# A change to a kernel

A Trainium2 kernel in Tile. Each change is traced through the code before it is run; then its result is given, and at the end why.

## The inputs

From the reference program:

~~~python
D_MODEL = 1024
BATCH = 1
SEQ = 256
DEPTH = 2
HEAD_DIM = 64
ROT_DIM = HEAD_DIM // 4
ROPE_THETA = 500000.0
QBLK = 128
DILATED_GROUPS = ((128, 1), (512, 4), (2048, 16))
A_HEADS_PER_GROUP = 2
A_HEADS = A_HEADS_PER_GROUP * len(DILATED_GROUPS)
B_HEADS = 4
IDX_HEADS = 4
IDX_DIM = 64
DSA_TOPK = 256
C_HEADS = 4
D_HEADS = 4
N_BRANCH = 4
D_FF = 2816
LN_EPS = 1e-5
DEEPNORM_ALPHA = (2 * DEPTH) ** 0.25
DEEPNORM_BETA = (8 * DEPTH) ** -0.25
A_QKV_W = 3 * A_HEADS * HEAD_DIM
B_QKV_W = 3 * B_HEADS * HEAD_DIM
IDX_Q_W = IDX_HEADS * IDX_DIM
IDX_K_W = IDX_DIM
IDX_W_W = IDX_HEADS
C_QKV_W = 3 * C_HEADS * HEAD_DIM
D_QKV_W = 3 * D_HEADS * HEAD_DIM
FG_W = D_HEADS
GATE_W = N_BRANCH * D_MODEL
OFF_B = A_QKV_W
OFF_IQ = OFF_B + B_QKV_W
OFF_IK = OFF_IQ + IDX_Q_W
OFF_IW = OFF_IK + IDX_K_W
OFF_C = OFF_IW + IDX_W_W
OFF_D = OFF_C + C_QKV_W
OFF_FG = OFF_D + D_QKV_W
OFF_GATE = OFF_FG + FG_W
N_IN = OFF_GATE + GATE_W
F32 = jnp.float32
~~~

The reference program's inputs, by name, type and shape:

~~~text
x: float32 [1, 256, 1024]
c: float32 [1, 1024]
ada_w: float32 [2, 1024, 9216]
ada_b: float32 [2, 9216]
ln_g: float32 [2, 3, 1024]
ln_b: float32 [2, 3, 1024]
ffn_w_in: float32 [2, 2, 1024, 5632]
ffn_w_out: float32 [2, 2, 2816, 1024]
mix_w_in: float32 [2, 1024, 7880]
mix_b_gate: float32 [2, 4096]
mix_b_forget: float32 [2, 4]
mix_w_branch: float32 [2, 896, 1024]
mix_w_out: float32 [2, 1024, 1024]
~~~

## The kernel

This version passes the check below. Parts that the changes do not touch are left out, as marked.

~~~python
import math
from contextlib import ExitStack
import numpy as np
import concourse.bass as bass
import concourse.tile as tile
from concourse import mybir
# ... lines 7 to 12 stand in the diff
D = 1024
T = 256
DEPTH = 2
DFF = 2816
NF = DFF // 128
KT = D // 128
HD = 64
ROT = 16
THETA = 500000.0
# ... lines 22 to 29 stand in the diff
CQ, CK, CV = C0, C0 + 256, C0 + 512
# ... lines 31 to 46 stand in the diff
    c[:, C_ID:C_ID + 128] = np.eye(128)
    c[:, C_ONE:C_ONE + 128] = 1.0
    c[:, C_Q:C_Q + 128] = 0.25
    c[:, C_SUF:C_SUF + 128] = (i[:, None] >= i[None, :])
    c[:, C_FOX:C_FOX + 128] = -(i[:, None] <= i[None, :]).astype(np.float32)
    c[:, C_FOX + 128:C_FOX + 256] = -1.0
    half = ROT // 2
    inv = np.float32(THETA) ** (-(np.arange(half, dtype=np.float32) * np.float32(2.0 / ROT)))
    ang = np.arange(T, dtype=np.float32)[:, None] * inv[None, :].astype(np.float32)
    cos, sin = np.cos(ang.astype(np.float64)).T, np.sin(ang.astype(np.float64)).T
    ct, st = np.ones((128, T)), np.zeros((128, T))
    for b in (0, 64):
        ct[b:b + 8], ct[b + 8:b + 16] = cos, cos
# ... lines 60 to 79 stand in the diff
    wp = ctx.enter_context(tc.tile_pool(name="wp", bufs=3))
    ap_ = ctx.enter_context(tc.tile_pool(name="ap", bufs=2))
    sp = ctx.enter_context(tc.tile_pool(name="sp", bufs=2))
    mp = ctx.enter_context(tc.tile_pool(name="mp", bufs=1))
    pacc = ctx.enter_context(tc.tile_pool(name="pacc", bufs=4, space=PSUM))
    pmm = ctx.enter_context(tc.tile_pool(name="pmm", bufs=2, space=PSUM))
    ptp = ctx.enter_context(tc.tile_pool(name="ptp", bufs=2, space=PSUM))
    def acc_bank():
        return pacc.tile([P, 512], F32, tag="acc", name="acc")
    def mm_bank():
# ... lines 90 to 134 stand in the diff
            return hi[:, off:off + w], lo[:, off:off + w]
        return get
    def split_mm(ps, w, xh, xl, start, stop, w_stationary=True):
        wh, wl = w
        if w_stationary:
            nc.tensor.matmul(ps, lhsT=wh, rhs=xh, start=start, stop=False)
            nc.tensor.matmul(ps, lhsT=wh, rhs=xl, start=False, stop=False)
            nc.tensor.matmul(ps, lhsT=wl, rhs=xh, start=False, stop=stop)
        else:
# ... lines 144 to 211 stand in the diff
    def next_mod(i, nxt):
        st = mods[nxt]
        gd = ap_.tile([P, KT], F32, tag="gd", bufs=2, name="gd")
        bd = ap_.tile([P, KT], F32, tag="bd", bufs=2, name="bd")
        nc.vector.tensor_mul(gd, gcol_sb[:, i], st["scale"])
        nc.vector.tensor_mul(bd, bcol_sb[:, i], st["scale"])
        nc.vector.tensor_add(bd, bd, st["shift"])
        return gd, bd
    def residual(t, rt, accs, G, g, b, u, gdbd, final):
        r = rt[:, t]
        st6 = sp.tile([P, 2, 6], F32, tag="st6", name="st6")
        for h in range(2):
            hs = slice(h * 512, (h + 1) * 512)
            nc.vector.tensor_tensor(r[:, hs], accs[h], G[:, hs], op=ALU.mult)
            nc.vector.scalar_tensor_tensor(r[:, hs], xt[t][:, hs], ALPHA, r[:, hs], op0=ALU.mult, op1=ALU.add)
            nc.vector.bn_stats(st6[:, h], r[:, hs])
        mv = sp.tile([P, 2], F32, tag="mvar", name="mvar")
        nc.vector.bn_aggr(mv, st6)
# ... lines 230 to 263 stand in the diff
        def hidden(f):
            w = load(w_in[fi, f].rearrange("p a b -> p (a b)"), 2048)
            ps = mm_bank()
            for g in range(2):
# ... lines 268 to 278 stand in the diff
            nc.vector.tensor_sub(hl, h, hh.bitcast(F32))
            hs_[f] = (hh, hl)
        def wo(j):
# ... lines 282 to 319 stand in the diff
        def proj(src, n):
            w = load(src.rearrange("p a b -> p (a b)"), KT * n * 128)
            ps = mm_bank()
            for j in range(n):
                for kt in range(KT):
                    split_mm(ps[:, j * 256:(j + 1) * 256], w(kt * n * 128 + j * 128, 128),
                             uh[:, kt, :], ul[:, kt, :], kt == 0, kt == KT - 1)
            return [ps[:, j * 256:(j + 1) * 256] for j in range(n)]
# ... lines 328 to 335 stand in the diff
            nc.gpsimd.tensor_tensor(q, q, t3, op=ALU.add)
            return q
        def plain(ps, scale, name):
            q = mp.tile([P, T], F32, tag="qk", bufs=QB, name=name)
            nc.scalar.activation(q, ps, AF.Copy, scale=scale)
            return q
        V = mp.tile([P, 2, 1152], F32, tag="V", bufs=1, name="V")
        wf = mp.tile([P, 2, 8], F32, tag="wf", bufs=1, name="wf")
        def vproj(srcs, width, cols, extra=0):
            pss = [mm_bank() for _ in range(2)]
            for hf in range(2):
                w = load(srcs[hf].rearrange("p a b -> p (a b)"), 4 * width)
                for t in range(2):
                    for k in range(4):
                        kt = hf * 4 + k
                        split_mm(pss[t][:, :width], w(k * width, width), uh[:, kt, t * 128:(t + 1) * 128],
                                 ul[:, kt, t * 128:(t + 1) * 128], kt == 0, kt == KT - 1, w_stationary=False)
            for t in range(2):
                if extra:
                    nc.scalar.copy(wf[:, t], pss[t][:, :extra])
                nc.scalar.copy(V[:, t, cols:cols + width - extra], pss[t][:, extra:width])
        def vh(br, h, t):
            o = {"B": 0, "C": 256, "D": 512, "A": 768}[br] + h * 64
            return V[:, t, o:o + 64]
        def hd(tiles, h):
            return tiles[h // 2][64 * (h % 2):64 * (h % 2) + 64]
        def scores(ps, q, k, cols=(0, 128)):
            nc.tensor.matmul(ps[:, cols[0]:cols[0] + 128], lhsT=q[:, 0:128], rhs=k[:, 0:128], start=True, stop=True)
            nc.tensor.matmul(ps[:, cols[1]:cols[1] + 256], lhsT=q[:, 128:256], rhs=k, start=True, stop=True)
        def transposed(p0, p1):
            ps = tp_bank()
            nc.tensor.transpose(ps[:, 0:128], p0, ident)
# ... lines 368 to 389 stand in the diff
                init = 3.0e38
                for j, (ps, mask, c) in enumerate(lst):
                    m = mn[:, 2 * t + j:2 * t + j + 1]
                    nc.vector.tensor_tensor_reduce(s_out[:, c], ps, mask, 1.0, init, ALU.add, ALU.min, accum_out=m)
                    init = m
                nc.scalar.activation(s_out[:, cols], s_out[:, cols], AF.Exp, bias=init, scale=-1.0, accum_out=su[:, t:t + 1])
            nc.vector.reciprocal(su, su)
            for t, (lst, cols) in enumerate(parts):
                nc.vector.tensor_scalar(s_out[:, cols], s_out[:, cols], su[:, t:t + 1], None, op0=ALU.mult)
# ... lines 399 to 407 stand in the diff
        isc = mp.tile([P, 384], F32, tag="isc", bufs=1, name="isc")
        for h in range(4):
            ps = acc_bank()
            scores(ps, hd(iq, h), ik[64 * (h % 2):64 * (h % 2) + 64])
            rel = sp.tile([P, 384], F32, tag="p", bufs=3, name="rel")
            nc.scalar.activation(rel, ps[:, :384], AF.Relu)
            for t, c in enumerate((slice(0, 128), slice(128, 384))):
                w = wf[:, t, h:h + 1]
                if h == 0:
# ... lines 417 to 454 stand in the diff
                p = sp.tile([P, 1152], F32, tag="pa", bufs=1, name="pa")
                ps0 = acc_bank()
                ps1 = acc_bank()
                ps2 = acc_bank()
                dst = [(ps1, 0), (ps1, 256), (ps2, 0)]
                for g in range(3):
                    q, k = hd(qa, g * 2 + h), hd(ka, g * 2 + h)
# ... lines 462 to 483 stand in the diff
        merged = mp.tile([P, KT, T], F32, tag="big8", bufs=3, name="merged")
        mh = ml = None
        tg = {}
        def gates(bi, prs):
# ... lines 488 to 494 stand in the diff
                tg[bi, pr] = t
        KO = {0: (0, 1), 1: (1, 2), 2: (3, 2), 3: (5, 2)}
        def branch(bi, last):
            b = BR_ORDER[bi]
            k0, nk = KO[b]
            src = mbrA[l] if b == 0 else mbr[l, b - 1]
            w = load(src.rearrange("p a b -> p (a b)"), nk * D)
            for pr in range(4):
# ... lines 503 to 512 left out
                else:
                    nc.vector.scalar_tensor_tensor(t, t, 1.0, ps, op0=ALU.add, op1=ALU.mult)
                    eng = nc.vector if last else nc.gpsimd
                    eng.tensor_tensor(mg, mg, t, op=ALU.add)
                if last:
# ... lines 518 to 520 left out
                    nc.vector.scalar_tensor_tensor(lslice, mg, 0.5, hslice.bitcast(F32), op0=ALU.mult, op1=ALU.subtract)
        gates(0, range(4))
        step()
        branch(0, False)
        zm = mp.tile([P, 2048], F32, tag="big8", bufs=3, name="zm")[:, :1544]
        e = mp.tile([P, 2048], F32, tag="big8", bufs=3, name="e")[:, :1544]
        for h in range(4):
            ps = acc_bank()
# ... lines 529 to 535 stand in the diff
        nc.scalar.activation(e, zm, AF.Abs)
        nc.scalar.activation(e, e, AF.Exp, scale=-1.0)
        nc.scalar.activation(e, e, AF.Ln, bias=1.0)
        nc.vector.scalar_tensor_tensor(e, zm, 0.0, e, op0=ALU.max, op1=ALU.add)
        lf = sp.tile([P, 8], F32, tag="lf", bufs=1, name="lf")
# ... lines 541 to 547 stand in the diff
                nc.tensor.matmul(ps[:, 0:256], lhsT=suf, rhs=m0, start=True, stop=False)
                nc.tensor.matmul(ps[:, 128:256], lhsT=ones, rhs=m1, start=False, stop=True)
                nc.tensor.matmul(ps[:, 256:384], lhsT=suf, rhs=m1, start=True, stop=True)
# ... lines 551 to 564 stand in the diff
                    nc.gpsimd.tensor_scalar(lb[:, t], ones, lf[:, 4 * t + h:4 * t + h + 1], None, op0=ALU.mult)
                ps = acc_bank()
                q, k = hd(dq, h), hd(dk, h)
                nc.tensor.matmul(ps[:, 0:128], lhsT=q[:, 0:128], rhs=k[:, 0:128], start=True, stop=False)
                nc.tensor.matmul(ps[:, 0:128], lhsT=lb[:, 0], rhs=fox[:, 0:128], start=False, stop=True)
# ... lines 570 to 577 stand in the diff
        branch(2, False)
        gates(3, range(4))
        while steps:
            step()
        mh = mp.tile([P, KT, T], F32R, tag="big8", bufs=3, name="mh")
        ml = mp.tile([P, KT, T], F32R, tag="big8", bufs=3, name="ml")
        branch(3, True)
        accs = [acc_bank() for _ in range(4)]
        ws = []
        for c in range(4):
            w = load(mwo[l, c].rearrange("p a b -> p (a b)"), 2048)
            ws.append(w)
            if c < 2:
                for kk in range(2):
                    kt = 2 * c + kk
                    for t in range(2):
# ... lines 594 to 599 stand in the diff
        gdbd = next_mod(i, nxt)
        for t in range(2):
            for h in range(2):
                for c in (2, 3):
                    for kk in range(2):
                        kt = 2 * c + kk
                        split_mm(accs[t * 2 + h], ws[c](kk * D + h * 512, 512), mh[:, kt, t * 128:(t + 1) * 128],
# ... lines 607 to 636 stand in the diff
    r = {}
# ... lines 638 to 646 stand in the diff
    r["ln_g"] = A(ln_g.reshape(L * 3, D))
# ... lines 648 to 653 stand in the diff
    r["mik"] = A(np.concatenate([ik, ik], axis=-1))
    r["mpair"] = A(np.stack([np.concatenate([mi[..., a:a + 128], mi[..., b:b + 128]], axis=-1) for a, b in PAIRS], axis=1))
    v0 = np.concatenate([mi[..., IW0:IW0 + 4], mi[..., FG0:FG0 + 4], mi[..., BV:BV + 256], mi[..., CV:CV + 128]], axis=-1)
    r["mv0"] = A(v0.reshape(L, 128, 2, 4, 392).transpose(0, 2, 1, 3, 4))
    v1 = mi[..., AV:AV + 384]
    v2 = np.concatenate([mi[..., CV + 128:CV + 256], mi[..., DV:DV + 256]], axis=-1)
    r["mv12"] = A(np.stack([v1, v2], axis=1).reshape(L, 2, 128, 2, 4, 384).transpose(0, 1, 3, 2, 4, 5))
    r["mbrA"] = A(mix_w_branch[:, :128].reshape(L, 128, 1, D))
    r["mbr"] = A(mix_w_branch[:, 128:].reshape(L, 3, 2, 128, D).transpose(0, 1, 3, 2, 4))
# ... lines 663 to 669 stand in the diff
    from concourse.bass_utils import run_bass_kernel_spmd as _run
    ins = _layout(**{k: np.asarray(v) for k, v in inputs.items()})
# ... lines 672 to 681 left out
~~~

## The check

Each version is built for the chip and then run in the instruction-level simulator with its race detector on. The run must end, and the outputs must be finite and agree with the reference within bounds. A version can fail by a data race, a semaphore race, a deadlock, NaN or inf, wrong values, a read of memory that it has not written, or a refusal by the build. The simulator fills memory that was never written with NaN and refuses most reads of bytes that still belong to an earlier tile. Tile gives a tile its slot at its first write; tiles of one tag take their slots in the order in which the code first writes them, while other ready work may be reordered; a deadlock over slots is found when the kernel is built. The race detector takes semaphore waits and drains, with what follows from them, as order. Queue order serves between TensorE's matmuls and transposes, except in the row-tile case below; on another engine it does not order a compute instruction's write after an earlier compute instruction's read, whatever the distance. It also counts as data races, when nothing orders them, two engines on one PSUM bank and 32-partition quadrant, reads included; two matmuls from different row tiles of one tiling mode into one bank and quadrant; and two Pool instructions in which different Q7 cores both read or both write the same 16 partitions, the cores being counted from each operand's start partition. A wait on an engine's compute instruction covers its earlier compute instructions. Most reads of SBUF or PSUM bytes last written under another tensor's name are refused, padding included.

## Change 1, to the kernel above

~~~diff
--- before.py
+++ after.py
@@ -7,6 +7,7 @@
 from concourse._compat import with_exitstack
 F32 = mybir.dt.float32
 F32R = mybir.dt.float32r
+BF16 = mybir.dt.bfloat16
 AF = mybir.ActivationFunctionType
 ALU = mybir.AluOpType
 PSUM = bass.MemoryType.PSUM
@@ -22,8 +23,8 @@
 ALPHA = (2 * DEPTH) ** 0.25
 EPS = 1e-5
 TOPK = 64
-BIG = 1e30
-SENT = -3.0e38
+BIG = 2.0 ** 100
+SENT = -2.0 ** 127
 A0, B0, IQ0, IK0, IW0, C0, D0, FG0, G0 = 0, 1152, 1920, 2176, 2240, 2244, 3012, 3780, 3784
 AQ, AK, AV = A0, A0 + 384, A0 + 768
 BQ, BK, BV = B0, B0 + 256, B0 + 512
@@ -31,16 +32,20 @@
 DQ, DK, DV = D0, D0 + 256, D0 + 512
 PAIRS = [(IQ0, IQ0 + 128), (BQ, BQ + 128), (BK, BK + 128), (AQ, AQ + 128), (AQ + 256, AK),
          (AK + 128, AK + 256), (CQ, CQ + 128), (CK, CK + 128), (DQ, DQ + 128), (DK, DK + 128)]
-BR_ORDER = (1, 0, 2, 3)
+BR_ORDER = (0, 1, 2, 3)
 for _b in BR_ORDER:
     for _m in range(0, 8, 2):
         PAIRS.append((G0 + _b * D + _m * 128, G0 + _b * D + _m * 128 + 128))
 NQK = 10
 C_ID, C_ONE, C_Q, C_SUF, C_FOX = 0, 128, 256, 384, 512
 C_CQ, C_SQ, C_CK, C_SK = 768, 1024, 1280, 1536
-C_MC, C_MT, C_MA = 1792, 2176, 2560
-C_END = 2560 + 1152
-WB, QB = 4, 16
+C_END = 1792
+C_MC, C_MT, C_MA = 0, 384, 768
+M_END = 768 + 1152
+RB, WB, QB = 5, 6, 15
+HP = 300
+F0 = 4
+TG = 4
 def _consts():
     c = np.zeros((128, C_END), np.float32)
     i = np.arange(128)
@@ -60,20 +65,21 @@
         st[b:b + 8], st[b + 8:b + 16] = sin, -sin
     c[:, C_CQ:C_CQ + 256], c[:, C_SQ:C_SQ + 256] = -0.125 * ct, -0.125 * st
     c[:, C_CK:C_CK + 256], c[:, C_SK:C_SK + 256] = ct, st
+    m = np.zeros((128, M_END), np.float32)
     q0, q1, k = i[:, None], i[:, None] + 128, np.arange(256)[None, :]
     bad = lambda ok: np.where(ok, 0.0, BIG)
-    c[:, C_MC:C_MC + 128] = bad(k[:, :128] <= q0)
-    c[:, C_MC + 128:C_MC + 384] = bad(k <= q1)
-    c[:, C_MT:C_MT + 256] = -bad(i[:, None] < np.arange(256)[None, :])
-    c[:, C_MT + 256:C_MT + 384] = -bad(i[:, None] < i[None, :])
+    m[:, C_MC:C_MC + 128] = bad(k[:, :128] <= q0)
+    m[:, C_MC + 128:C_MC + 384] = bad(k <= q1)
+    m[:, C_MT:C_MT + 256] = -bad(i[:, None] < np.arange(256)[None, :])
+    m[:, C_MT + 256:C_MT + 384] = -bad(i[:, None] < i[None, :])
     rules = [lambda d: (d >= 0) & (d <= 128), lambda d: (d >= 0) & (d % 4 == 0), lambda d: (d >= 0) & (d % 16 == 0)]
     for g, rule in enumerate(rules):
-        c[:, C_MA + g * 128:C_MA + g * 128 + 128] = bad(rule(q0 - k[:, :128]))
-        c[:, C_MA + 384 + g * 256:C_MA + 384 + g * 256 + 256] = bad(rule(q1 - k))
-    return c
+        m[:, C_MA + g * 128:C_MA + g * 128 + 128] = bad(rule(q0 - k[:, :128]))
+        m[:, C_MA + 384 + g * 256:C_MA + 384 + g * 256 + 256] = bad(rule(q1 - k))
+    return c, m
 @with_exitstack
-def trunk(ctx: ExitStack, tc: tile.TileContext, x, xT, cT, ada0, ada, ada_b, gcol, bcol, ln_g, ln_b,
-          w_in, w_out, mik, mpair, mv0, mv12, mbrA, mbr, mwo, bgate, bforget, consts, out):
+def trunk(ctx: ExitStack, tc: tile.TileContext, x, xT, cT, crow, ada0, adac, adag, adab, w_in0, ada_b, gcol, bcol, ln_g, ln_b,
+          w_in, w_out, mik, mpair, mv0, mv12, mbrA, mbr, mwo, bgate, bforget, consts, masks, out):
     nc = tc.nc
     P = 128
     cp = ctx.enter_context(tc.tile_pool(name="cp", bufs=1))
@@ -90,45 +96,55 @@
         return pmm.tile([P, 512], F32, tag="mm", name="mm")
     def tp_bank():
         return ptp.tile([P, 512], F32, tag="tp", name="tp")
+    cond_row = cp.tile([P, D], F32, name="cond_row")
+    nc.scalar.dma_start(cond_row, crow.partition_broadcast(P))
+    adab_sb = cp.tile([P, DEPTH * 3, 2, KT], F32, name="adab")
+    nc.scalar.dma_start(adab_sb, adab)
+    cond = cp.tile([P, KT], F32, name="cond")
+    nc.scalar.dma_start(cond, cT)
+    def silu(v, n, tag):
+        t = sp.tile([P, n], F32, tag=tag, bufs=1, name="sg")
+        nc.scalar.activation(t, v, AF.Tanh, scale=0.5)
+        nc.vector.scalar_tensor_tensor(v, t, 1.0, v, op0=ALU.add, op1=ALU.mult)
+        nc.vector.tensor_scalar(v, v, 0.5, None, op0=ALU.mult)
+    silu(cond_row, D, "pa")
+    nc.gpsimd.tensor_scalar(adab_sb[:, :, 1], adab_sb[:, :, 1], 1.0, None, op0=ALU.add)
     cs = cp.tile([P, C_END], F32, name="cs")
-    cT_sb = cp.tile([P, KT], F32, name="cT")
-    xT_sb = mp.tile([P, KT, T], F32, tag="big8", bufs=3, name="xT")
-    nc.scalar.dma_start(cT_sb, cT)
-    nc.scalar.dma_start(cs, consts)
-    nc.scalar.dma_start(xT_sb, xT)
+    ms = cp.tile([P, M_END], BF16, name="ms")
     gcol_sb = cp.tile([P, 6, KT], F32, name="gcol")
     bcol_sb = cp.tile([P, 6, KT], F32, name="bcol")
-    nc.scalar.dma_start(gcol_sb, gcol)
-    nc.scalar.dma_start(bcol_sb, bcol)
-    bg_sb = cp.tile([P, DEPTH, 32], F32, name="bg")
+    hb_sb = cp.tile([P, DEPTH, 32], F32, name="hb")
     bf_sb = cp.tile([P, DEPTH, 4], F32, name="bf")
-    nc.scalar.dma_start(bg_sb, bgate)
-    nc.scalar.dma_start(bf_sb, bforget)
+    nhalf = cp.tile([P, 1], F32, name="nhalf")
+    nc.gpsimd.memset(nhalf, -0.5)
     xt = [ap_.tile([P, D], F32, tag=f"x{t}", bufs=1, name=f"x{t}") for t in range(2)]
-    for t in range(2):
-        nc.scalar.dma_start(xt[t], x[t])
     ident = cs[:, C_ID:C_ID + 128]
     ones = cs[:, C_ONE:C_ONE + 128]
-    ones1 = cs[:, C_ONE:C_ONE + 1]
-    nhalf = cp.tile([P, 1], F32, name="nhalf")
-    nc.gpsimd.memset(nhalf, -0.5)
-    hb_sb = cp.tile([P, DEPTH, 32], F32, name="hb")
-    nc.gpsimd.tensor_scalar(hb_sb, bg_sb, 0.5, None, op0=ALU.mult)
-    cond = cp.tile([P, KT], F32, name="cond")
-    nc.scalar.activation(cond, cT_sb, AF.Tanh, scale=0.5)
-    nc.vector.scalar_tensor_tensor(cond, cond, 1.0, cT_sb, op0=ALU.add, op1=ALU.mult)
-    nc.vector.tensor_scalar(cond, cond, 0.5, None, op0=ALU.mult)
+    def small_inputs():
+        silu(cond, KT, "sg8")
+        nc.sync.dma_start(cs, consts)
+        mf = mp.tile([P, 2048], F32, tag="big8", bufs=3, name="mf")
+        nc.sync.dma_start(mf[:, :M_END], masks)
+        nc.gpsimd.tensor_copy(ms, mf[:, :M_END])
+        nc.sync.dma_start(gcol_sb, gcol)
+        nc.sync.dma_start(bcol_sb, bcol)
+        nc.sync.dma_start(hb_sb, bgate)
+        nc.sync.dma_start(bf_sb, bforget)
+        nc.gpsimd.tensor_scalar(hb_sb, hb_sb, 0.5, None, op0=ALU.mult)
+        for t in range(2):
+            nc.sync.dma_start(xt[t], x[t])
     def load(src, n):
-        raw = wp.tile([P, 2048], F32, tag="raw", bufs=3, name="raw")
-        nc.sync.dma_start(raw[:, :n], src)
         half = n if n <= 1024 else n // 2
         parts = []
-        for o in range(0, n, half):
-            hi = wp.tile([P, 1024], F32R, tag="hi", bufs=WB, name="hi")
-            lo = wp.tile([P, 1024], F32R, tag="lo", bufs=WB, name="lo")
-            nc.scalar.copy(hi[:, :half], raw[:, o:o + half])
-            nc.vector.tensor_sub(lo[:, :half], raw[:, o:o + half], hi[:, :half].bitcast(F32))
-            parts.append((hi, lo))
+        with tc.high_priority(offset=HP):
+            for o in range(0, n, half):
+                raw = wp.tile([P, 1024], F32, tag="raw", bufs=RB, name="raw")
+                nc.sync.dma_start(raw[:, :half], src[:, o:o + half])
+                hi = wp.tile([P, 1024], F32R, tag="hi", bufs=WB, name="hi")
+                lo = wp.tile([P, 1024], F32R, tag="lo", bufs=WB, name="lo")
+                nc.scalar.copy(hi[:, :half], raw[:, :half])
+                nc.vector.tensor_sub(lo[:, :half], raw[:, :half], hi[:, :half].bitcast(F32))
+                parts.append((hi, lo))
         def get(off, w):
             hi, lo = parts[off // half]
             off %= half
@@ -144,68 +160,58 @@
             nc.tensor.matmul(ps, lhsT=xh, rhs=wh, start=start, stop=False)
             nc.tensor.matmul(ps, lhsT=xh, rhs=wl, start=False, stop=False)
             nc.tensor.matmul(ps, lhsT=xl, rhs=wh, start=False, stop=stop)
-    def ada_vec(l, s, v, done):
-        box = {}
-        def first():
-            acc = ap_.tile([P, D], F32, tag="adaacc", bufs=1, name="adaacc")
-            nc.gpsimd.memset(acc, 0.0)
-            if v:
-                nc.gpsimd.memset(acc[32:33, :], 1.0)
-            nc.gpsimd.dma_start(acc[0:1, :], ada_b[l, s, v])
-            box["acc"] = acc
-        def chunk(c):
-            acc = box["acc"]
-            raw = wp.tile([P, 2048], F32, tag="raw", bufs=3, name="raw")
-            nc.sync.dma_start(raw, ada[l, s, v, c].rearrange("p a b -> p (a b)"))
-            for j in range(2):
-                nc.vector.scalar_tensor_tensor(acc, raw[:, j * D:(j + 1) * D], cond[:, 2 * c + j:2 * c + j + 1], acc,
-                                               op0=ALU.mult, op1=ALU.add)
+    mods = {(l, s): {} for l in range(DEPTH) for s in range(3)}
+    def ada_cols(l, s, v):
+        key = ("shift", "scale")[v]
         def run(c):
             if c == 0:
-                first()
-            chunk(c)
+                mods[(l, s)][key] = ap_.tile([P, KT], F32, tag=key, bufs=2, name=key)
+            t = mods[(l, s)][key]
+            for n in (2 * c, 2 * c + 1):
+                raw = wp.tile([P, 1024], F32, tag="raw", bufs=RB, name="raw")
+                nc.sync.dma_start(raw, adac[l, s, v, n])
+                nc.vector.tensor_tensor_reduce(raw, raw, cond_row, 1.0, adab_sb[:, l * 3 + s, v, n:n + 1],
+                                               ALU.mult, ALU.add, accum_out=t[:, n:n + 1])
+        return [lambda c=c: run(c) for c in range(4)]
+    def ada_gate(l, s):
+        box = {}
+        def run(c):
+            if c == 0:
+                acc = ap_.tile([P, D], F32, tag="row", bufs=3, name="adaacc")
+                nc.gpsimd.memset(acc, 0.0)
+                nc.gpsimd.memset(acc[32:33, :], 1.0)
+                nc.gpsimd.dma_start(acc[0:1, :], ada_b[l, s, 2])
+                box["acc"] = acc
+            acc = box["acc"]
+            for k in (2 * c, 2 * c + 1):
+                raw = wp.tile([P, 1024], F32, tag="raw", bufs=RB, name="raw")
+                nc.sync.dma_start(raw, adag[l, s, k])
+                nc.vector.scalar_tensor_tensor(acc, raw, cond[:, k:k + 1], acc, op0=ALU.mult, op1=ALU.add)
             if c == 3:
-                done(box["acc"])
+                G = ap_.tile([P, D], F32, tag="row", bufs=3, name="G")
+                cm = ones if s == 1 else cs[:, C_Q:C_Q + 128]
+                for h in range(2):
+                    ps = tp_bank()
+                    nc.tensor.matmul(ps, lhsT=cm, rhs=acc[:, h * 512:(h + 1) * 512], start=True, stop=True)
+                    nc.scalar.copy(G[:, h * 512:(h + 1) * 512], ps)
+                mods[(l, s)]["G"] = G
         return [lambda c=c: run(c) for c in range(4)]
-    def to_cols(store, key):
-        def f(acc):
-            ps = tp_bank()
-            for n in range(KT):
-                nc.tensor.matmul(ps[:, n:n + 1], lhsT=acc[:, n * 128:(n + 1) * 128], rhs=ones1, start=True, stop=True)
-            t = ap_.tile([P, KT], F32, tag=key, bufs=2, name=key)
-            nc.vector.tensor_copy(t, ps[:, :KT])
-            store[key] = t
-        return f
-    def to_row(store, key, cmat):
-        def f(acc):
-            t = ap_.tile([P, D], F32, tag="G", bufs=1, name="G")
-            for h in range(2):
-                ps = tp_bank()
-                nc.tensor.matmul(ps, lhsT=cmat, rhs=acc[:, h * 512:(h + 1) * 512], start=True, stop=True)
-                nc.scalar.copy(t[:, h * 512:(h + 1) * 512], ps)
-            store[key] = t
-        return f
-    mods = {(l, s): {} for l in range(DEPTH) for s in range(3)}
-    def ada_steps(l, s, which):
-        st = mods[(l, s)]
-        cm = ones if s == 1 else cs[:, C_Q:C_Q + 128]
-        steps = []
-        for v in which:
-            steps += ada_vec(l, s, v, (to_cols(st, "shift"), to_cols(st, "scale"), to_row(st, "G", cm))[v])
-        return steps
     def new_u():
         uh = mp.tile([P, KT, T], F32R, tag="uh", bufs=1, name="uh")
         ul = mp.tile([P, KT, T], F32R, tag="ul", bufs=1, name="ul")
         return uh, ul
-    def modulate(src, uh, ul, gd, bd):
+    def modulate(src, uh, ul, gd, bd, on_act):
         n = src.shape[-1]
         nc.scalar.activation(uh, src, AF.Identity, bias=bd, scale=gd)
-        tmp = sp.tile([P, T], F32, tag="tmp", bufs=5, name="utmp")
-        nc.vector.tensor_scalar(tmp[:, :n], src, gd, bd, op0=ALU.mult, op1=ALU.add)
+        tmp = sp.tile([P, T], F32, tag="tmp", bufs=4, name="utmp")
+        if on_act:
+            nc.scalar.activation(tmp[:, :n], src, AF.Identity, bias=bd, scale=gd)
+        else:
+            nc.vector.tensor_scalar(tmp[:, :n], src, gd, bd, op0=ALU.mult, op1=ALU.add)
         nc.vector.tensor_sub(ul, tmp[:, :n], uh.bitcast(F32))
     def rows(i):
-        g = ap_.tile([P, D], F32, tag="grow", bufs=1, name="grow")
-        b = ap_.tile([P, D], F32, tag="brow", bufs=1, name="brow")
+        g = ap_.tile([P, D], F32, tag="row", bufs=3, name="grow")
+        b = ap_.tile([P, D], F32, tag="row", bufs=3, name="brow")
         nc.gpsimd.dma_start(g, ln_g[i].partition_broadcast(P))
         nc.gpsimd.dma_start(b, ln_b[i].partition_broadcast(P))
         return g, b
@@ -230,34 +236,37 @@
         rstd = sp.tile([P, 1], F32, tag="rstd", name="rstd")
         nc.gpsimd.tensor_scalar(rstd, mv[:, 1:2], EPS, None, op0=ALU.add)
         nc.gpsimd.tensor_tensor(rstd, rstd, nhalf, op=ALU.pow)
+        xn = ap_.tile([P, D], F32, tag=f"x{t}", bufs=1, name=f"x{t}")
+        if final:
+            for h in range(2):
+                hs = slice(h * 512, (h + 1) * 512)
+                nc.vector.scalar_tensor_tensor(xn[:, hs], r[:, hs], mv[:, 0:1], g[:, hs], op0=ALU.subtract, op1=ALU.mult)
+                nc.vector.scalar_tensor_tensor(xn[:, hs], xn[:, hs], rstd, b[:, hs], op0=ALU.mult, op1=ALU.add)
+                nc.sync.dma_start(out[t, :, hs], xn[:, hs])
+            return
         nc.vector.tensor_scalar(r, r, mv[:, 0:1], rstd, op0=ALU.subtract, op1=ALU.mult)
         if u is not None:
             gd, bd = gdbd
             for q in range(2):
-                ps = acc_bank()
+                ps = tp_bank()
                 for j in range(4):
                     kt = q * 4 + j
                     nc.tensor.transpose(ps[:, j * 128:(j + 1) * 128], r[:, kt * 128:(kt + 1) * 128], ident)
                 for j in range(4):
                     kt = q * 4 + j
                     modulate(ps[:, j * 128:(j + 1) * 128], u[0][:, kt, t * 128:(t + 1) * 128],
-                             u[1][:, kt, t * 128:(t + 1) * 128], gd[:, kt:kt + 1], bd[:, kt:kt + 1])
-        eng = nc.vector if final else nc.gpsimd
-        xn = ap_.tile([P, D], F32, tag=f"x{t}", bufs=1, name=f"x{t}")
+                             u[1][:, kt, t * 128:(t + 1) * 128], gd[:, kt:kt + 1], bd[:, kt:kt + 1], True)
         for h in range(2):
             hs = slice(h * 512, (h + 1) * 512)
-            eng.tensor_tensor(xn[:, hs], r[:, hs], g[:, hs], op=ALU.mult)
-            eng.tensor_tensor(xn[:, hs], xn[:, hs], b[:, hs], op=ALU.add)
-            if final:
-                nc.sync.dma_start(out[t, :, hs], xn[:, hs])
+            nc.gpsimd.tensor_tensor(xn[:, hs], r[:, hs], g[:, hs], op=ALU.mult)
+            nc.gpsimd.tensor_tensor(xn[:, hs], xn[:, hs], b[:, hs], op=ALU.add)
         xt[t] = xn
-    def ffn(l, s, u, nxt, steps):
+    def ffn(l, s, u, nxt, steps, first=False):
         fi = l * 2 + (1 if s == 2 else 0)
         i = l * 3 + s
         uh, ul = u
         steps = list(steps)
-        per = len(steps) / (NF - 3)
-        grow, brow = rows(i)
+        per = len(steps) / (NF - 3 - (F0 if first else 0))
         hs_, wo_ = {}, {}
         accs = None
         ran = 0
@@ -268,11 +277,13 @@
                 for kt in range(KT):
                     split_mm(ps[:, g * 256:(g + 1) * 256], w(kt * 256 + g * 128, 128),
                              uh[:, kt, :], ul[:, kt, :], kt == 0, kt == KT - 1)
+            post(f, ps[:, :256], ps[:, 256:])
+        def post(f, pg, pu):
             th = mp.tile([P, T], F32, tag="qk", bufs=QB, name="th")
-            nc.scalar.activation(th, ps[:, :256], AF.Tanh, scale=0.5)
-            nc.vector.scalar_tensor_tensor(th, th, 1.0, ps[:, :256], op0=ALU.add, op1=ALU.mult)
+            nc.scalar.activation(th, pg, AF.Tanh, scale=0.5)
+            nc.vector.scalar_tensor_tensor(th, th, 1.0, pg, op0=ALU.add, op1=ALU.mult)
             h = mp.tile([P, T], F32, tag="qk", bufs=QB, name="h")
-            nc.vector.tensor_tensor(h, th, ps[:, 256:], op=ALU.mult)
+            nc.vector.tensor_tensor(h, th, pu, op=ALU.mult)
             hh = mp.tile([P, T], F32R, tag="qk", bufs=QB, name="hh")
             hl = mp.tile([P, T], F32R, tag="qk", bufs=QB, name="hl")
             nc.scalar.copy(hh, h)
@@ -282,38 +293,50 @@
             if j not in wo_:
                 wo_[j] = load(w_out[fi, j].rearrange("p a b -> p (a b)"), 2048)
             return wo_[j]
-        def down(f, t):
-            w = wo(f // 2)
+        def down(f, t, h):
             hh, hl = hs_[f]
-            for h in range(2):
-                split_mm(accs[t * 2 + h], w((f % 2) * D + h * 512, 512), hh[:, t * 128:(t + 1) * 128],
-                         hl[:, t * 128:(t + 1) * 128], f == 0, f == NF - 1, w_stationary=False)
-        for f in range(NF):
+            split_mm(accs[t * 2 + h], wo(f // 2)((f % 2) * D + h * 512, 512), hh[:, t * 128:(t + 1) * 128],
+                     hl[:, t * 128:(t + 1) * 128], f == 0, f == NF - 1, w_stationary=False)
+        f0, j = 0, 0
+        if first:
+            f0 = F0
+            banks = [acc_bank() for _ in range(4)] + [mm_bank() for _ in range(2)] + [tp_bank() for _ in range(2)]
+            for n in range(KT):
+                first_block(n, u)
+                w = load(w_in0[n].rearrange("p a b -> p (a b)"), F0 * 256)
+                for k, ps in enumerate(banks):
+                    split_mm(ps[:, :256], w(k * 128, 128), uh[:, n], ul[:, n], n == 0, n == KT - 1)
+            small_inputs()
+            for f in range(F0):
+                post(f, banks[2 * f][:, :256], banks[2 * f + 1][:, :256])
+        for f in range(f0, NF):
             hidden(f)
-            while steps and ran < per * (f + 1):
+            while steps and ran < per * (f + 1 - f0):
                 steps.pop(0)()
                 ran += 1
-            if f >= 2 and f % 2 == 0 and f < NF - 2:
+            while 2 * j + 1 < min(f, NF - 4):
                 if accs is None:
                     accs = [acc_bank() for _ in range(4)]
-                for ff in (f - 2, f - 1):
+                for ff in (2 * j, 2 * j + 1):
                     for t in range(2):
-                        down(ff, t)
-        tail = range(NF - 4, NF)
+                        for h in range(2):
+                            down(ff, t, h)
+                j += 1
+        grow, brow = rows(i)
         G = mods[(l, s)]["G"]
         nu = new_u() if nxt is not None else None
         rt = mp.tile([P, 2, D], F32, tag="big8", bufs=3, name="rt")
         gdbd = next_mod(i, nxt) if nxt is not None else None
         for t in range(2):
-            for f in tail:
-                down(f, t)
+            for h in range(2):
+                for f in range(2 * j, NF):
+                    down(f, t, h)
             residual(t, rt, accs[t * 2:t * 2 + 2], G, grow, brow, nu, gdbd, nxt is None)
         return nu
     def mixer(l, u, nxt, steps):
         i = l * 3 + 1
         uh, ul = u
         steps = list(steps)
-        grow, brow = rows(i)
         def step():
             if steps:
                 steps.pop(0)()
@@ -328,8 +351,8 @@
         shuf = [(j ^ 8) if j < 16 else j for j in range(32)]
         def rope(ps, c, s, name):
             q = mp.tile([P, T], F32, tag="qk", bufs=QB, name=name)
-            t2 = sp.tile([P, T], F32, tag="tmp", bufs=5, name="t2")
-            t3 = sp.tile([P, T], F32, tag="tmp", bufs=5, name="t3")
+            t2 = sp.tile([P, T], F32, tag="tmp", bufs=4, name="t2")
+            t3 = sp.tile([P, T], F32, tag="tmp", bufs=4, name="t3")
             nc.vector.tensor_tensor(t2, ps, cs[:, s:s + 256], op=ALU.mult)
             nc.vector.tensor_tensor(q, ps, cs[:, c:c + 256], op=ALU.mult)
             nc.vector.stream_shuffle(t3, t2, shuf)
@@ -368,22 +391,25 @@
             nc.tensor.transpose(ps[:, 128:256], p1[:, 0:128], ident)
             nc.tensor.transpose(ps[:, 256:384], p1[:, 128:256], ident)
             pt = sp.tile([P, 384], F32, tag="pt", bufs=3, name="pt")
-            nc.vector.tensor_copy(pt, ps[:, :384])
+            nc.scalar.copy(pt, ps[:, :384])
             return pt
-        def pv(y, h, pairs):
-            o = y[64 * (h % 2):64 * (h % 2) + 64]
-            n = len(pairs)
-            for j, (v0, v1, pt) in enumerate(pairs):
-                nc.tensor.matmul(o[:, 0:256], lhsT=v0, rhs=pt[:, 0:256], start=j == 0, stop=False)
-                nc.tensor.matmul(o[:, 128:256], lhsT=v1, rhs=pt[:, 256:384], start=False, stop=j == n - 1)
+        def pv(y, heads):
+            n = len(next(iter(heads.values())))
+            for i in range(n):
+                for j in heads:
+                    v0, v1, pt = heads[j][i]
+                    nc.tensor.matmul(y[64 * j:64 * j + 64, 0:256], lhsT=v0, rhs=pt[:, 0:256], start=i == 0, stop=False)
+                for j in heads:
+                    v0, v1, pt = heads[j][i]
+                    nc.tensor.matmul(y[64 * j:64 * j + 64, 128:256], lhsT=v1, rhs=pt[:, 256:384], start=False, stop=i == n - 1)
         ys = {}
         def y_out(y, k):
-            yh = mp.tile([P, T], F32R, tag="yh", bufs=6, name="yh")
-            yl = mp.tile([P, T], F32R, tag="yl", bufs=6, name="yl")
+            yh = mp.tile([P, T], F32R, tag="yh", bufs=4, name="yh")
+            yl = mp.tile([P, T], F32R, tag="yl", bufs=4, name="yl")
             nc.scalar.copy(yh, y[:, :256])
             nc.vector.tensor_sub(yl, y[:, :256], yh.bitcast(F32))
             ys[k] = (yh, yl)
-        def soft(s_out, parts, sums_n):
+        def soft(s_out, parts):
             mn = sp.tile([P, 4], F32, tag="mn", bufs=3, name="mn")
             su = sp.tile([P, 2], F32, tag="su", bufs=3, name="su")
             for t, (lst, cols) in enumerate(parts):
@@ -399,9 +425,9 @@
         def soft_head(ps, mask):
             p = sp.tile([P, 384], F32, tag="p", bufs=3, name="p")
             s0, s1 = slice(0, 128), slice(128, 384)
-            soft(p, [([(ps[:, s0], mask[:, s0], s0)], s0), ([(ps[:, s1], mask[:, s1], s1)], s1)], 2)
+            soft(p, [([(ps[:, s0], mask[:, s0], s0)], s0), ([(ps[:, s1], mask[:, s1], s1)], s1)])
             return transposed(p[:, s0], p[:, s1])
-        mcaus = cs[:, C_MC:C_MC + 384]
+        mcaus = ms[:, C_MC:C_MC + 384]
         ik = rope(proj(mik[l], 1)[0], C_CK, C_SK, "ik")
         iq = [rope(p, C_CK, C_SK, f"iq{j}") for j, p in enumerate(proj(mpair[l, 0], 2))]
         vproj([mv0[l, 0], mv0[l, 1]], 392, 0, extra=8)
@@ -417,38 +443,30 @@
                     nc.vector.tensor_scalar(isc[:, c], rel[:, c], w, None, op0=ALU.mult)
                 else:
                     nc.vector.scalar_tensor_tensor(isc[:, c], rel[:, c], w, isc[:, c], op0=ALU.mult, op1=ALU.add)
-        wk = sp.tile([P, 384], F32, tag="p", bufs=3, name="wk")
+        wk = mp.tile([P, 384], F32, tag="wk", bufs=1, name="wk")
         nc.vector.scalar_tensor_tensor(isc, mcaus, SENT / BIG, isc, op0=ALU.mult, op1=ALU.add)
-        for t, c in enumerate((slice(0, 128), slice(128, 384))):
-            for rnd in range(TOPK // 8):
-                src = isc if rnd == 0 else wk
+        rounds = [(t, r) for r in range(TOPK // 8) for t in range(2)]
+        def topk(n):
+            for t, r in rounds[:n]:
+                c = (slice(0, 128), slice(128, 384))[t]
+                src = isc if r == 0 else wk
                 t8 = sp.tile([P, 8], F32, tag="t8", bufs=2, name="t8")
                 nc.vector.max(t8, src[:, c])
                 nc.vector.match_replace(wk[:, c], t8, src[:, c], SENT)
-        nc.vector.tensor_tensor(isc, isc, wk, op=ALU.is_equal)
-        nc.vector.tensor_scalar(isc, isc, BIG, None, op0=ALU.mult)
-        qb = [rope(p, C_CQ, C_SQ, f"q{j}") for j, p in enumerate(proj(mpair[l, 1], 2))]
-        kb = [rope(p, C_CK, C_SK, f"k{j}") for j, p in enumerate(proj(mpair[l, 2], 2))]
+            del rounds[:n]
         def attn_b():
+            topk(len(rounds))
+            nc.vector.tensor_tensor(isc, isc, wk, op=ALU.is_equal)
+            nc.vector.tensor_scalar(isc, isc, BIG, None, op0=ALU.mult)
             for j in range(2):
-                y = acc_bank()
+                pts = []
                 for h in (2 * j, 2 * j + 1):
                     ps = acc_bank()
                     scores(ps, hd(qb, h), hd(kb, h))
-                    pt = soft_head(ps, isc)
-                    pv(y, h, [(vh("B", h, 0), vh("B", h, 1), pt)])
+                    pts.append([(vh("B", h, 0), vh("B", h, 1), soft_head(ps, isc))])
+                y = acc_bank()
+                pv(y, dict(enumerate(pts)))
                 y_out(y, 1 + j)
-        step()
-        a0, a1 = proj(mpair[l, 3], 2)
-        qa = [rope(a0, C_CQ, C_SQ, "qa0"), rope(a1, C_CQ, C_SQ, "qa1")]
-        a0, a1 = proj(mpair[l, 4], 2)
-        qa.append(rope(a0, C_CQ, C_SQ, "qa2"))
-        ka = [rope(a1, C_CK, C_SK, "ka0")]
-        a0, a1 = proj(mpair[l, 5], 2)
-        ka += [rope(a0, C_CK, C_SK, "ka1"), rope(a1, C_CK, C_SK, "ka2")]
-        step()
-        vproj([mv12[l, 0, 0], mv12[l, 0, 1]], 384, 768)
-        attn_b()
         def attn_a():
             y = acc_bank()
             for h in range(2):
@@ -462,22 +480,43 @@
                     nc.tensor.matmul(ps0[:, g * 128:g * 128 + 128], lhsT=q[:, 0:128], rhs=k[:, 0:128], start=True, stop=True)
                     d, o = dst[g]
                     nc.tensor.matmul(d[:, o:o + 256], lhsT=q[:, 128:256], rhs=k, start=True, stop=True)
-                m = cs[:, C_MA:C_MA + 1152]
+                m = ms[:, C_MA:C_MA + 1152]
                 soft(p, [([(ps0[:, :384], m[:, 0:384], slice(0, 384))], slice(0, 384)),
                          ([(ps1, m[:, 384:896], slice(384, 896)), (ps2[:, :256], m[:, 896:1152], slice(896, 1152))],
-                          slice(384, 1152))], 2)
+                          slice(384, 1152))])
                 prs = []
                 for g in range(3):
                     pt = transposed(p[:, g * 128:g * 128 + 128], p[:, 384 + g * 256:640 + g * 256])
                     prs.append((vh("A", g * 2 + h, 0), vh("A", g * 2 + h, 1), pt))
-                pv(y, h, prs)
+                pv(y, {h: prs})
             y_out(y, 0)
         step()
+        a0, a1 = proj(mpair[l, 3], 2)
+        qa = [rope(a0, C_CQ, C_SQ, "qa0"), rope(a1, C_CQ, C_SQ, "qa1")]
+        topk(2)
+        a0, a1 = proj(mpair[l, 4], 2)
+        qa.append(rope(a0, C_CQ, C_SQ, "qa2"))
+        ka = [rope(a1, C_CK, C_SK, "ka0")]
+        topk(2)
+        a0, a1 = proj(mpair[l, 5], 2)
+        ka += [rope(a0, C_CK, C_SK, "ka1"), rope(a1, C_CK, C_SK, "ka2")]
+        topk(2)
+        step()
+        vproj([mv12[l, 0, 0], mv12[l, 0, 1]], 384, 768)
+        topk(2)
+        qb = [rope(p, C_CQ, C_SQ, f"q{j}") for j, p in enumerate(proj(mpair[l, 1], 2))]
+        attn_a()
+        topk(2)
+        kb = [rope(p, C_CK, C_SK, f"k{j}") for j, p in enumerate(proj(mpair[l, 2], 2))]
+        topk(2)
+        step()
         cq = [plain(p, 0.125, f"cq{j}") for j, p in enumerate(proj(mpair[l, 6], 2))]
+        topk(2)
         ck = [plain(p, 1.0, f"ck{j}") for j, p in enumerate(proj(mpair[l, 7], 2))]
+        topk(2)
+        vproj([mv12[l, 1, 0], mv12[l, 1, 1]], 384, 384)
+        attn_b()
         step()
-        attn_a()
-        vproj([mv12[l, 1, 0], mv12[l, 1, 1]], 384, 384)
         dq = [plain(p, -0.125, f"dq{j}") for j, p in enumerate(proj(mpair[l, 8], 2))]
         dk = [plain(p, 1.0, f"dk{j}") for j, p in enumerate(proj(mpair[l, 9], 2))]
         step()
@@ -488,7 +527,7 @@
             b = BR_ORDER[bi]
             for pr in prs:
                 pp = proj(mpair[l, NQK + bi * 4 + pr], 2)
-                t = sp.tile([P, 2, T], F32, tag="tg", bufs=5, name="tg")
+                t = sp.tile([P, 2, T], F32, tag="tg", bufs=TG, name="tg")
                 for j in range(2):
                     k = b * 8 + pr * 2 + j
                     nc.scalar.activation(t[:, j], pp[j], AF.Tanh, bias=hb_sb[:, l, k:k + 1], scale=0.5)
@@ -529,7 +568,7 @@
             q, k = hd(cq, h), hd(ck, h)
             nc.tensor.matmul(ps[:, 0:256], lhsT=k[:, 0:128], rhs=q, start=True, stop=True)
             nc.tensor.matmul(ps[:, 256:384], lhsT=k[:, 128:256], rhs=q[:, 128:256], start=True, stop=True)
-            nc.vector.tensor_tensor(zm[:, h * 384:(h + 1) * 384], ps[:, :384], cs[:, C_MT:C_MT + 384], op=ALU.add)
+            nc.vector.tensor_tensor(zm[:, h * 384:(h + 1) * 384], ps[:, :384], ms[:, C_MT:C_MT + 384], op=ALU.add)
         for t in range(2):
             nc.vector.scalar_tensor_tensor(zm[:, 1536 + 4 * t:1540 + 4 * t], wf[:, t, 4:8], -1.0, bf_sb[:, l],
                                            op0=ALU.mult, op1=ALU.subtract)
@@ -541,7 +580,7 @@
         nc.gpsimd.tensor_copy(lf, e[:, 1536:1544])
         suf = cs[:, C_SUF:C_SUF + 128]
         for j in range(2):
-            y = acc_bank()
+            hv = []
             for h in (2 * j, 2 * j + 1):
                 m0, m1 = e[:, h * 384:h * 384 + 256], e[:, h * 384 + 256:h * 384 + 384]
                 ps = acc_bank()
@@ -551,14 +590,16 @@
                 a = zm[:, h * 384:(h + 1) * 384]
                 nc.vector.tensor_sub(a, a, ps[:, :384])
                 nc.scalar.activation(a, a, AF.Exp)
-                pv(y, h, [(vh("C", h, 0), vh("C", h, 1), a)])
+                hv.append([(vh("C", h, 0), vh("C", h, 1), a)])
+            y = acc_bank()
+            pv(y, dict(enumerate(hv)))
             y_out(y, 3 + j)
         gates(1, range(4))
         step()
         branch(1, False)
         fox = cs[:, C_FOX:C_FOX + 256]
         for j in range(2):
-            y = acc_bank()
+            hv = []
             for h in (2 * j, 2 * j + 1):
                 lb = sp.tile([P, 2, P], F32, tag="lb", bufs=2, name="lb")
                 for t in range(2):
@@ -570,8 +611,9 @@
                 nc.tensor.matmul(ps[:, 128:384], lhsT=q[:, 128:256], rhs=k, start=True, stop=False)
                 nc.tensor.matmul(ps[:, 128:384], lhsT=lb[:, 0], rhs=fox, start=False, stop=False)
                 nc.tensor.matmul(ps[:, 256:384], lhsT=lb[:, 1], rhs=fox[:, 0:128], start=False, stop=True)
-                pt = soft_head(ps, mcaus)
-                pv(y, h, [(vh("D", h, 0), vh("D", h, 1), pt)])
+                hv.append([(vh("D", h, 0), vh("D", h, 1), soft_head(ps, mcaus))])
+            y = acc_bank()
+            pv(y, dict(enumerate(hv)))
             y_out(y, 5 + j)
         gates(2, range(4))
         step()
@@ -594,6 +636,7 @@
                         for h in range(2):
                             split_mm(accs[t * 2 + h], w(kk * D + h * 512, 512), mh[:, kt, t * 128:(t + 1) * 128],
                                      ml[:, kt, t * 128:(t + 1) * 128], kt == 0, False, w_stationary=False)
+        grow, brow = rows(i)
         G = mods[(l, 1)]["G"]
         nu = new_u()
         rt = mp.tile([P, 2, D], F32, tag="big8", bufs=3, name="rt")
@@ -607,30 +650,22 @@
                                  ml[:, kt, t * 128:(t + 1) * 128], False, kt == KT - 1, w_stationary=False)
             residual(t, rt, accs[t * 2:t * 2 + 2], G, grow, brow, nu, gdbd, False)
         return nu
-    st = mods[(0, 0)]
+    xT_sb = mp.tile([P, KT, T], F32, tag="big8", bufs=3, name="xT")
+    c0 = sp.tile([P, KT, 2], F32, tag="c0", bufs=1, name="c0")
+    def first_block(n, u):
+        nc.sync.dma_start(xT_sb[:, n], xT[:, n])
+        for v in range(2):
+            raw = wp.tile([P, 1024], F32, tag="raw", bufs=RB, name="raw")
+            nc.sync.dma_start(raw, ada0[n, v])
+            nc.vector.tensor_tensor_reduce(raw, raw, cond_row, 1.0, adab_sb[:, 0, v, n:n + 1], ALU.mult, ALU.add,
+                                           accum_out=c0[:, n, v:v + 1])
+        modulate(xT_sb[:, n], u[0][:, n], u[1][:, n], c0[:, n, 1:2], c0[:, n, 0:1], False)
     u = new_u()
-    acc0 = mp.tile([P, KT, 2, P], F32, tag="big8", bufs=3, name="acc0")
-    nc.gpsimd.memset(acc0, 0.0)
-    nc.gpsimd.memset(acc0[32:33, :, 1], 1.0)
-    for v in range(2):
-        nc.gpsimd.dma_start(acc0[0:1, :, v], ada_b[0, 0, v].rearrange("o (a b) -> o a b", a=KT))
-    for n in range(KT):
-        raw = wp.tile([P, 2048], F32, tag="raw", bufs=3, name="raw")
-        nc.sync.dma_start(raw, ada0[n].rearrange("p a b -> p (a b)"))
-        a = acc0[:, n].rearrange("p a b -> p (a b)")
-        for k in range(KT):
-            nc.vector.scalar_tensor_tensor(a, raw[:, k * 256:(k + 1) * 256], cond[:, k:k + 1], a, op0=ALU.mult, op1=ALU.add)
-        ps = tp_bank()
-        for v in range(2):
-            nc.tensor.matmul(ps[:, v:v + 1], lhsT=acc0[:, n, v], rhs=ones1, start=True, stop=True)
-        cc = sp.tile([P, 2], F32, tag="cc", bufs=2, name="cc")
-        nc.vector.tensor_copy(cc, ps[:, :2])
-        modulate(xT_sb[:, n], u[0][:, n], u[1][:, n], cc[:, 1:2], cc[:, 0:1])
     for l in range(DEPTH):
-        u = ffn(l, 0, u, (l, 1), ada_steps(l, 0, (2,)) + ada_steps(l, 1, (0, 1, 2)))
-        u = mixer(l, u, (l, 2), ada_steps(l, 2, (0, 1)))
+        u = ffn(l, 0, u, (l, 1), ada_gate(l, 0) + ada_cols(l, 1, 0) + ada_cols(l, 1, 1), first=l == 0)
+        u = mixer(l, u, (l, 2), ada_gate(l, 1) + ada_cols(l, 2, 0) + ada_cols(l, 2, 1))
         nxt = (l + 1, 0) if l + 1 < DEPTH else None
-        u = ffn(l, 2, u, nxt, ada_steps(l, 2, (2,)) + (ada_steps(l + 1, 0, (0, 1)) if nxt else []))
+        u = ffn(l, 2, u, nxt, ada_gate(l, 2) + (ada_cols(l + 1, 0, 0) + ada_cols(l + 1, 0, 1) if nxt else []))
 def _layout(x, c, ada_w, ada_b, ln_g, ln_b, ffn_w_in, ffn_w_out, mix_w_in, mix_b_gate, mix_b_forget, mix_w_branch, mix_w_out):
     A = np.ascontiguousarray
     L = DEPTH
@@ -638,9 +673,12 @@
     r["x"] = A(x.reshape(2, 128, D))
     r["xT"] = A(x.reshape(T, KT, 128).transpose(2, 1, 0))
     r["cT"] = A(c.reshape(KT, 128).T)
-    aw = ada_w.reshape(L, KT, 128, 3, 3, D)
-    r["ada0"] = A(aw[0, :, :, 0, 0:2].reshape(KT, 128, 2, KT, 128).transpose(3, 1, 0, 2, 4).reshape(KT, 128, KT, 256))
-    r["ada"] = A(aw.reshape(L, 4, 2, 128, 3, 3, D).transpose(0, 4, 5, 1, 3, 2, 6))
+    r["crow"] = A(c.reshape(D))
+    aw = ada_w.reshape(L, D, 3, 3, KT, 128)
+    r["adac"] = A(aw[:, :, :, 0:2].transpose(0, 2, 3, 4, 5, 1))
+    r["ada0"] = A(r["adac"][0, 0].transpose(1, 0, 2, 3))
+    r["adag"] = A(aw[:, :, :, 2].transpose(0, 2, 1, 3, 4).reshape(L, 3, KT, 128, D))
+    r["adab"] = A(ada_b.reshape(L * 3, 3, KT, 128)[:, 0:2].transpose(3, 0, 1, 2))
     r["ada_b"] = A(ada_b.reshape(L, 3, 3, 1, D))
     r["gcol"] = A(ln_g.reshape(L * 3, KT, 128).transpose(2, 0, 1))
     r["bcol"] = A(ln_b.reshape(L * 3, KT, 128).transpose(2, 0, 1))
@@ -648,6 +686,7 @@
     r["ln_b"] = A(ln_b.reshape(L * 3, D))
     wi = ffn_w_in.reshape(2 * L, KT, 128, 2, NF, 128)
     r["w_in"] = A(wi.transpose(0, 4, 2, 1, 3, 5).reshape(2 * L, NF, 128, KT, 256))
+    r["w_in0"] = A(r["w_in"][0, :F0].transpose(2, 1, 0, 3))
     r["w_out"] = A(ffn_w_out.reshape(2 * L, NF // 2, 2, 128, D).transpose(0, 1, 3, 2, 4))
     mi = mix_w_in.reshape(L, KT, 128, -1).transpose(0, 2, 1, 3)
     ik = mi[..., IK0:IK0 + 64]
@@ -663,7 +702,7 @@
     r["mwo"] = A(mix_w_out.reshape(L, 4, 2, 128, D).transpose(0, 1, 3, 2, 4))
     r["bgate"] = A(mix_b_gate.reshape(L, 32, 128).transpose(2, 0, 1))
     r["bforget"] = A(np.broadcast_to(mix_b_forget[None], (128, L, 4)))
-    r["consts"] = _consts()
+    r["consts"], r["masks"] = _consts()
     return r
 def kernel(**inputs):
     import concourse.bacc as _bacc
~~~

### Trace

1. Hunks in order.
- Constants: `BIG`=2^100, `SENT`=-2^127, `BR_ORDER` (0,1,2,3), masks split off, `RB, WB, QB = 5, 6, 15`, `TG`=4.
- `_consts`, signature: separate `masks`; new DRAM inputs.
- Prologue: `cond_row`, `adab_sb`, bf16 `ms`, `small_inputs`; `load` uses [P,1024] `raw` under `high_priority`.
- `ada_cols`, `ada_gate`, `rows`: reduce with `accum_out`; shared tag `row`, 3 slots; `tmp` 4.
- `residual`: new final path, `tp` banks, `on_act`.
- `ffn`: `post`, `down(f,t,h)`, first phase on 8 banks, `rows` moved.
- Mixer: ScalarE `pt` copy, interleaved `pv`, `yh`/`yl` 4, spread `topk`, A before B, `tg` 4.
- Driver and `_layout`: `first_block`, `c0`, `adac`, `adag`, `adab`, `w_in0`.

2. Are the masks exact? 2^100 is exact in bf16. `SENT / BIG` = -2^27, so `mcaus` times it gives -2^127 = `SENT`, finite, and adding a score leaves it unchanged. A causally masked entry replaced by `match_replace` still equals `isc`, so `is_equal` marks it masked. `ms` is written by `nc.gpsimd.tensor_copy(ms, mf[:, :M_END])`, SBUF to SBUF, over the 1920 columns the DMA filled. Each mask op takes one PSUM tensor and one SBUF tensor.

3. Who writes before the first read? `first_block` reads `cond_row`, `adab_sb`, `xT_sb[:, n]` and `c0[:, n]`, all written earlier in code. `cs`, `cond`, `xt`, `gcol_sb`, `hb_sb` come from `small_inputs()`, which precedes `post` and every step. The first phase reads none of them: `to_cols` and the `ones1` matmuls are gone. `silu` gives (tanh(v/2)+1)·v·0.5.

4. Layouts. `adac` is (L, s, v, KT, 128, D_in): partition p of block n holds the weight column of output n·128+p, reduced against `cond_row`. The argument order matches `soft`: out, two inputs, 1.0, init, ops. The init `adab_sb[:, l*3+s, v, n:n+1]` is the bias, with +1 on v=1 only, as `if v:` gave. The gate keeps its 1.0 in partition 32. `adag[l, s, k]` is 128 input rows by D outputs. `w_in0[n]` is (128, F0, 256), so `w(k * 128, 128)` with k=2f+g is gate at `banks[2f]` and up at `banks[2f+1]`, which `post` takes in that order.

5. Can the first phase deadlock on PSUM? It holds 4+2+2 = 8 banks, each started at n=0 and stopped at n=7. Neither `first_block`, `load` nor `small_inputs` asks for a bank. `post(0..3)` frees all eight, and `hidden(4)` takes `mm` after `post(2)`. No cycle forms.

6. `ffn` loop, first call. Four posts leave 8 `qk` tiles. f=4 adds `th, h, hh, hl`: peak 12 of 15. Then `2*j+1 < 4` runs j=0,1. f=6 runs j=2; f=18 runs j=8 (17<18); j ends at 9 and the tail is 18..21, 8 tiles plus 2 transient. Each `accs` bank starts at f=0 and stops at f=21. The tail holds `wo(9)`, `wo(10)`: 4 of 6 `hi` slots. Steps: 12 at per=0.8 finish at f=18 (15·0.8); the last `ffn` runs 4 at 4/19, the fourth at f=14. `G` exists before it is read.

7. Tag `row`, write order `adaacc`, `G`, `grow`, `brow`. `brow` takes the slot of `adaacc`, whose last readers are the two `G` matmuls, earlier in code. The next `adaacc` needs the old `G`, released by `residual(1)`, also earlier. Three live at most, since `rows(i)` now follows all steps in both `ffn` and `mixer`. The two Pool memsets overlap on partition 32 under different cores; both name `acc`, so Tile records the write-after-write and places the wait.

8. Mixer slots. `yh`: y0, y1, y2 are written, `branch(0)` has b=0 with `KO` (0,1) and frees y0; C adds y3, y4: four live. `branch(1)` frees y1, y2 before y5, y6: four again. It fits exactly; the body of `branch` is partly left out. `tg`: each `gates` writes four tiles after the previous `branch` consumed four. `qk`: qa, ka, qb = 8; later qb, kb, cq, ck = 8. `pt`: three in A, two in B and D, of 3. `big8`: `xT`, `mf`, `rt`, then the mixer's trios. `acc` in `attn_a`: y plus three = 4.

9. `topk`. `rounds` has 16 entries; eight `topk(2)` calls empty it before `attn_b`. r=0 reads `isc` and writes both ranges of `wk`; later rounds read `wk`, which has its own tag. `TOPK` = 64 against `DSA_TOPK` = 256 is a constant the diff leaves alone. A reads V 768.., B reads 0..256, both projected earlier; C and D columns 384..768 are written before their use.

10. Does interleaved `pv` clear the other head's bits? Head 0 writes partitions 0-63, head 1 writes 64-127. The Trainium skill, "PSUM — Partial Sum Buffer", states that a first matmul clears bits only in the quadrants it writes and warns against two groups in one quadrant. These quadrants are disjoint. Columns 128:256 accumulate on bits set by the 0:256 matmul. All operands span 128 rows, so one row tile is in play.

11. `residual`. Final: (r−mean)·g, then ·rstd+b, equal to the normalised form. `xn` is first written after both reads of `xt[t]`, which frees the single slot. With `on_act` only ScalarE reads the `tp` bank; VectorE's `tensor_sub` reads SBUF.

12. `high_priority` hoists loads, but `raw`, `hi`, `lo` keep code order within each tag. Every `raw` is freed by one or two instructions that need at most a `hi`/`lo` slot, and those are freed by matmuls earlier in code. The definition of `high_priority` is not among the printed lines.

13. SBUF bytes per partition, small tiles rounded to 32.
- cp: 4096+384+32+7168+3840+192+192+256+32+32 = 16224.
- wp: (5+6+6)·4096 = 69632.
- ap: 8192+12288+128+128 = 20736.
- sp: pa 4608, p 4608, pt 4608, tmp 4096, tg 8192, lb 2048, small tags 640 = 28800.
- mp: 24576+16384+15360+9216+64+8192+1536+1536 = 76864.
The total is 212256. The Trainium skill, "SBUF — State Buffer", gives about 208 KiB usable, leaving about 600 bytes. The earlier version sums to 210336 the same way. Lines 503 to 512 and 518 to 520 are left out and may hold a tile.

14. Weighing. No printed line yields a certain fault. The possible ones rank as follows: refusal for space, with about 600 bytes to spare against an approximate limit, would be met first; a slot deadlock on `row` or `yh`, both exactly full, comes second. The riskiest new access is `brow` entering the three-slot `row` tag, closed by `grow, brow = rows(i)` standing after the last step. The version is expected to pass.

Verdict before the run: it passes the check (chance of passing: 66 in 100).

### Result

The version passed the check.

## Why change 1 passed

A near version deadlocked:

~~~text
DeadlockException: Deadlock detected!
Tile tp_3078 (needed by I-3079, InstMatmult from kernel.py::390) is waiting for a slot of tag 'tp' (without tag= or offset=, a tile's tag is its name) of pool 'ptp' (bufs=2); all of that tag's slots are held by tp_3066, tp_3072.
Tile pt_3070 (needed by I-3071, InstTensorCopy from kernel.py::394) is waiting for a slot of tag 'pt' (without tag= or offset=, a tile's tag is its name) of pool 'sp' (bufs=3); all of that tag's slots are held by pt_3032, pt_3038, pt_3044.
[cut]
~~~

From that version to this one:

~~~diff
--- before.py
+++ after.py
@@ -395,10 +395,10 @@
             return pt
         def pv(y, heads):
-            n = len(heads[0])
+            n = len(next(iter(heads.values())))
             for i in range(n):
-                for j in range(2):
+                for j in heads:
                     v0, v1, pt = heads[j][i]
                     nc.tensor.matmul(y[64 * j:64 * j + 64, 0:256], lhsT=v0, rhs=pt[:, 0:256], start=i == 0, stop=False)
-                for j in range(2):
+                for j in heads:
                     v0, v1, pt = heads[j][i]
                     nc.tensor.matmul(y[64 * j:64 * j + 64, 128:256], lhsT=v1, rhs=pt[:, 256:384], start=False, stop=i == n - 1)
@@ -466,8 +466,8 @@
                     pts.append([(vh("B", h, 0), vh("B", h, 1), soft_head(ps, isc))])
                 y = acc_bank()
-                pv(y, pts)
+                pv(y, dict(enumerate(pts)))
                 y_out(y, 1 + j)
         def attn_a():
-            heads = []
+            y = acc_bank()
             for h in range(2):
                 p = sp.tile([P, 1152], F32, tag="pa", bufs=1, name="pa")
@@ -489,7 +489,5 @@
                     pt = transposed(p[:, g * 128:g * 128 + 128], p[:, 384 + g * 256:640 + g * 256])
                     prs.append((vh("A", g * 2 + h, 0), vh("A", g * 2 + h, 1), pt))
-                heads.append(prs)
-            y = acc_bank()
-            pv(y, heads)
+                pv(y, {h: prs})
             y_out(y, 0)
         step()
@@ -595,5 +593,5 @@
                 hv.append([(vh("C", h, 0), vh("C", h, 1), a)])
             y = acc_bank()
-            pv(y, hv)
+            pv(y, dict(enumerate(hv)))
             y_out(y, 3 + j)
         gates(1, range(4))
@@ -616,5 +614,5 @@
                 hv.append([(vh("D", h, 0), vh("D", h, 1), soft_head(ps, mcaus))])
             y = acc_bank()
-            pv(y, hv)
+            pv(y, dict(enumerate(hv)))
             y_out(y, 5 + j)
         gates(2, range(4))
~~~

The deciding place is tag `pt` (`bufs=3`) in `attn_a`: each head calls `transposed` three times, and only `pv` reads the results. `pv(y, {h: prs})` stands inside the `h` loop, so in code order head 0's three tiles are consumed before head 1 writes any. `for j in heads` lets `pv` take one head, and `y = acc_bank()` before the loop still fits: `y`, `ps0`, `ps1` and `ps2` are 4 of 4.

The near version ran `heads.append(prs)` and called `pv(y, heads)` after the loop, which makes six `pt` tiles for three slots. In its `pv`, head 1's first matmul, which needs the fourth `pt`, precedes head 0's read of `pt[:, 256:384]`. The message fits: `pt_3070` waits on `pt_3032`, `pt_3038` and `pt_3044`, likely head 0's three. `tp_3078` then waits on `tp_3066` and `tp_3072`, likely head 1's uncopied transposes. The message is cut, so the edge that closes the cycle is inferred.

The rule comes from the code's `bufs` and the message: when all of its tag's slots are held, a tile waits until a holder has had its last access. Here no more tiles than `bufs` are live before their reader. `attn_b` interleaves two heads safely because it holds two `pt` tiles. The chip was not run.

The trace in hindsight. Step 8 decided it with "`pt`: three in A", but it did not quote `pv(y, {h: prs})`, and step 14 left `pt` out of the exactly full tags.

False steps:
- Step 2, "Each mask op takes one PSUM tensor": `scalar_tensor_tensor(isc, mcaus, SENT / BIG, isc, ...)` reads two SBUF tensors.
- Step 3, `cond` "come from `small_inputs()`": the prologue's DMA loads it; `small_inputs` applies `silu`.
- Step 6, "finish at f=18": the twelfth step runs at f=17, as 11 < 0.8·14 = 11.2.
- Step 12, "need at most a `hi`/`lo` slot": the first reduce of each `ada_cols` vector is also the first write of `t`, so it needs a slot of tag `shift` or `scale`, and the first reduce in `first_block` needs the `c0` slot.

Step 13's sums recount. Steps 8 and 13 rested partly on left-out lines, step 12 on the unseen `high_priority`; step 9 left 64 against 256 unresolved. The pass settles space and the `row` and `yh` slots.

To carry over. When a change moves a consumer such as `pv` out of a loop to interleave heads, count the tiles of each tag that are written before their last reader in code order, per call site, and compare the count with that tag's `bufs`.
